# A change to a kernel

A Trainium2 kernel in Tile for eight cores. Each change is traced through the code before it is run; then its result is given, and at the end why.

## The inputs

From the reference program:

~~~python
D_MODEL = 1024
BATCH = 1
SEQ = 256
DEPTH = 1
MEM_LEN = 256
CONV_W = 512
CONV_WIDTH = 3
ATT_HEADS = 8
ATT_DH = 64
ATT_W = ATT_HEADS * ATT_DH
MOBA_BLOCK = 256
MOBA_TOPK = 3
Q_CHUNK = 16
MEM_HEADS = 4
MEM_DH = 128
MEM_W = MEM_HEADS * MEM_DH
NUM_BUCKETS = 32
MAX_EXACT = NUM_BUCKETS // 2
MAX_DISTANCE = 1024
D_FF = 2816
FFN_CONV_WIDTH = 3
N_BRANCHES = 3
RMS_EPS = 1e-6
NEG = -1e30
IN_SPLITS = [CONV_W, CONV_W, CONV_W, ATT_W, ATT_W, ATT_W, MEM_W, D_MODEL, D_MODEL, D_MODEL]
IN_COLS = sum(IN_SPLITS)
IN_OFFSETS = list(np.cumsum(IN_SPLITS)[:-1])
kernel_name = "hybrid_conv_moba_mem_gated_block"
_drawn_inputs = setup_float32
def setup_float32(seed: int = 0) -> dict:
    key = jax.random.key(0)
    ks = jax.random.split(key, 20)
    def nrm(k, shape, scale):
        return jax.random.normal(k, shape, jnp.float32) * scale
    def gain(k):
        return 1.0 + nrm(k, (DEPTH, D_MODEL), 0.05)
    return {
        "x": nrm(ks[0], (BATCH, SEQ, D_MODEL), 1.0),
        "mem": nrm(ks[1], (BATCH, MEM_LEN, D_MODEL), 1.0),
        "rel_bias": nrm(ks[2], (NUM_BUCKETS, ATT_HEADS), 0.5),
        "g_pre_mix": gain(ks[3]),
        "g_post_mix": gain(ks[4]),
        "g_pre_ffn": gain(ks[5]),
        "g_post_ffn": gain(ks[6]),
        "g_mem": gain(ks[7]),
        "w_in": nrm(ks[8], (DEPTH, D_MODEL, IN_COLS), D_MODEL ** -0.5),
        "b_gate": nrm(ks[9], (DEPTH, N_BRANCHES * D_MODEL), 0.01),
        "conv_mix_w": nrm(ks[10], (DEPTH, CONV_WIDTH, CONV_W), CONV_WIDTH ** -0.5),
        "w_conv_out": nrm(ks[11], (DEPTH, CONV_W, D_MODEL), CONV_W ** -0.5),
        "w_attn_out": nrm(ks[12], (DEPTH, ATT_W, D_MODEL), ATT_W ** -0.5),
        "w_mem_kv": nrm(ks[13], (DEPTH, D_MODEL, 2 * MEM_W), D_MODEL ** -0.5),
        "w_mem_out": nrm(ks[14], (DEPTH, MEM_W, D_MODEL), MEM_W ** -0.5),
        "w_out": nrm(ks[15], (DEPTH, D_MODEL, D_MODEL), D_MODEL ** -0.5),
        "w_up": nrm(ks[16], (DEPTH, D_MODEL, 2 * D_FF), D_MODEL ** -0.5),
        "ffn_conv_w": nrm(ks[17], (DEPTH, FFN_CONV_WIDTH, 2 * D_FF), FFN_CONV_WIDTH ** -0.5),
        "ffn_conv_b": nrm(ks[18], (DEPTH, 2 * D_FF), 0.01),
        "w_down": nrm(ks[19], (DEPTH, D_FF, D_MODEL), D_FF ** -0.5),
    }
def setup_float32(seed=0):
    import zlib
    import numpy as np
    out = dict(_drawn_inputs(seed))
    spreads = {}
    factors = {'g_mem': 8.0, 'b_gate': 8.0, 'ffn_conv_b': 6.877, 'rel_bias': 4.922}
    for name, (base, spread) in spreads.items():
        noise = np.random.default_rng([zlib.crc32(name.encode()), seed]).standard_normal(out[name].shape)
        drawn = base * np.exp(spread * noise) if base else spread * noise
        out[name] = __import__('jax').numpy.asarray(drawn.astype(out[name].dtype))
    for name, factor in factors.items():
        out[name] = (out[name] * factor).astype(out[name].dtype)
    return out
def setup_inputs():
    return {k: jnp.asarray(v).astype(jnp.bfloat16) for k, v in setup_float32(0).items()}
~~~

## The kernel

This version passes the check below.

~~~python
import numpy as np
import ml_dtypes
from concourse import mybir
import concourse.bass as bass
from concourse.libnrt import TRN2_NUM_CORES_PER_NODE, PhysicalAddress, get_dma_mask_from_physical, logical_to_physical_core_id
BF = mybir.dt.bfloat16
F32 = mybir.dt.float32
I32 = mybir.dt.int32
ALU = mybir.AluOpType
ACTF = mybir.ActivationFunctionType
AX = mybir.AxisListType
ALL = ("core_a", "core_b", "hbm")
GROUPS = [list(range(8))]
BUCKET_START = [0, 1, 2, 3, 4, 5, 6, 7, 8, 9, 10, 11, 12, 13, 14, 15, 16, 21, 27, 35, 46, 59, 77, 99, 128, 166, 216, 256]
EPS = 1e-6
LNEXP = "natural_log_exp_and_others"
def input_shard_spec():
    return {
        "rel_bias": (None, ALL),
        "mem": (None, None, "hbm"),
        "g_mem": (None, "hbm"),
        "w_mem_kv": (None, "hbm", None),
        "w_out": (None, ALL, None),
        "w_down": (None, ALL, None),
    }
def _pair_plan(node):
    phys_of = [logical_to_physical_core_id(c, node, trn_type="TRN2") for c in range(TRN2_NUM_CORES_PER_NODE)]
    return {src: (phys_of[c ^ 1], get_dma_mask_from_physical(src, phys_of[c ^ 1])) for c, src in enumerate(phys_of)}
def _bucket_table():
    c = np.zeros((33, 384), np.float32)
    dist = 255 - np.arange(384)
    for b in range(27):
        c[b] = (dist >= BUCKET_START[b]) & (dist < BUCKET_START[b + 1])
    c[32] = dist < 0
    return c.astype(ml_dtypes.bfloat16)
def kernel(tc, ins, outs):
    engines = {mybir.EngineType.PE, mybir.EngineType.SP, mybir.EngineType.DVE, mybir.EngineType.Activation, mybir.EngineType.Pool}
    with (
        tc.sbuf_pool(name="sb", bufs=1) as sb,
        tc.tile_pool(name="ps", bufs=7, space=bass.MemoryType.PSUM) as ps,
        tc.tile_pool(name="pw", bufs=1, space=bass.MemoryType.PSUM) as pw,
        tc.manual_schedule(engines=engines),
    ):
        _body(tc, ins, outs, sb, ps, pw)
def _body(tc, ins, outs, sb, ps, pw):
    nc = tc.nc
    out = outs[0]
    x, mem = ins["x"], ins["mem"]
    w_in = ins["w_in"]
    table = nc.inline_tensor(_bucket_table(), name="bucket_table")
    def bank(dt=F32):
        return ps.tile([128, 512 if dt == F32 else 1024], dt, name="bank", tag="bank")
    def after(inst, dep, why):
        tc.add_manual_dep(
            inst.ins, dep.ins.name, mybir.DependencyInfo(mybir.DependencyClass.Sync, mybir.DependencyReason.DATA), reason=why
        )
    x_sb = sb.tile([128, 2, 1024], BF, name="x_sb")
    mem_sb = sb.tile([128, 2, 512], BF, name="mem_sb")
    relb = sb.tile([33, 1], BF, name="relb")
    oh = sb.tile([33, 384], BF, name="oh")
    pm = sb.tile([32, 128], BF, name="pm")
    pf = sb.tile([8, 352], BF, name="pf")
    zeros = sb.tile([128, 512], BF, name="zeros")
    nc.vector.memset(zeros[:], 0.0)
    nc.vector.memset(relb[32:33, :], -1e30)
    nc.vector.memset(pm[:], 0.0)
    for t in range(2):
        nc.sync.dma_start(out=x_sb[:, t, :], in_=x[0, t * 128:(t + 1) * 128, :])
    nc.scalar.preload_act_table_set(LNEXP)
    nc.gpsimd.dma_start(out=pm[8:12, :], in_=ins["g_mem"][0].rearrange("(k p) -> k p", p=128))
    nc.gpsimd.dma_start(out=relb[0:32, :], in_=ins["rel_bias"][:, :])
    nc.gpsimd.dma_start(out=oh[:], in_=table[:, :])
    nc.scalar.dma_start(out=pm[0:8, :], in_=ins["g_pre_mix"][0].rearrange("(k p) -> k p", p=128))
    nc.scalar.dma_start(out=mem_sb[:], in_=mem[0].rearrange("(t p) c -> p t c", p=128))
    pid = nc.sync.partition_id()
    gpid = nc.gpsimd.partition_id()
    head = pid // 2
    phalf = nc.tensor.partition_id() % 2
    ones = sb.tile([128, 128], F32, name="ones")
    nc.vector.memset(ones[:], 1.0)
    ident = sb.tile([128, 128], BF, name="ident")
    nc.gpsimd.affine_select(
        out=ident[:], in_=ones[:], compare_op=ALU.is_equal, fill=0.0, base=0, pattern=[[-1, 128]], channel_multiplier=1
    )
    nc.gpsimd.dma_start(out=pm[16:19, :], in_=ins["b_gate"][0].rearrange("(b c) -> b c", b=3)[:, bass.ds(gpid * 128, 128)])
    nc.gpsimd.dma_start(out=pm[19:22, 64:128], in_=ins["conv_mix_w"][0, :, bass.ds(gpid * 64, 64)])
    flip = sb.tile([128, 128], BF, name="flip")
    nc.gpsimd.affine_select(
        out=flip[:], in_=ones[:], compare_op=ALU.is_equal, fill=0.0, base=-127, pattern=[[1, 128]], channel_multiplier=1
    )
    eps1 = sb.tile([128, 1], F32, name="eps1")
    nc.vector.memset(eps1[:], EPS)
    eps4 = sb.tile([128, 1], F32, name="eps4")
    nc.vector.memset(eps4[:], 4 * EPS)
    bones = sb.tile([128, 128], F32, name="bones")
    nc.vector.memset(bones[:], 1.0 / 1024)
    b3 = bones[:].rearrange("p (j q) -> p j q", q=4)
    warm_ps = pw.tile([128, 512], F32, name="warm_ps")
    def warm(n, cols=512):
        for _ in range(n):
            nc.tensor.matmul(warm_ps[:, 0:cols], lhsT=zeros[:, 0:128], rhs=zeros[:, 0:cols], start=True, stop=True)
    def load_in(dst, col, n, step=64):
        return nc.sync.dma_start(
            out=dst, in_=w_in[0, :, bass.ds(pid * step + col, n)].rearrange("(k p) c -> p k c", p=128)
        )
    def load_pair(dst, base, gap):
        for s in range(2):
            load_in(dst[:, :, s * 64:s * 64 + 64], base + s * gap, 64)
    wmkv = sb.tile([128, 2, 4, 128], BF, name="wmkv")
    for s in range(2):
        nc.sync.dma_start(
            out=wmkv[:, s], in_=ins["w_mem_kv"][0, :, bass.ds(head * 128 + 512 * s, 128)].rearrange("(k p) c -> p k c", p=128)
        )
    wqk = sb.tile([128, 8, 128], BF, name="wqk")
    load_pair(wqk[:], 1536, 512)
    wg = sb.tile([128, 3, 4, 256], BF, name="wg")
    def load_gate(b):
        rows = w_in[0, bass.ds((pid % 2) * 512, 512), bass.ds(head * 256 + 3584 + 1024 * b, 256)]
        return nc.sync.dma_start(out=wg[:, b], in_=rows.rearrange("(k p) c -> p k c", p=128))
    load_gate(0)
    wcvv = sb.tile([128, 8, 128], BF, name="wcvv")
    load_in(wcvv[:, :, 0:64], 1024, 64)
    for k in range(0, 8, 4):
        rows = w_in[0, k * 128:(k + 4) * 128, bass.ds(pid * 64 + 2560, 64)]
        nc.sync.dma_start(out=wcvv[:, k:k + 4, 64:128], in_=rows.rearrange("(k p) c -> p k c", p=128))
    wccb = sb.tile([128, 8, 128], BF, name="wccb")
    ldc = load_in(wccb[:, :, 0:64], 0, 64)
    load_in(wccb[:, :, 64:128], 512, 64)
    wqm = sb.tile([128, 8, 128], BF, name="wqm")
    ldq = nc.sync.dma_start(out=wqm[:], in_=w_in[0, :, bass.ds(head * 128 + 3072, 128)].rearrange("(k p) c -> p k c", p=128))
    load_gate(1)
    load_gate(2)
    wab = sb.tile([128, 8, 128], BF, name="wab")
    for i, nm in enumerate(("w_attn_out", "w_conv_out")):
        nc.sync.dma_start(
            out=wab[i * 64:(i + 1) * 64], in_=ins[nm][0, :, bass.ds(pid * 128, 128)].rearrange("(r p) c -> p r c", p=64)
        )
    ag1 = sb.tile([128, 8, 256], BF, name="ag1")
    ag2 = sb.tile([128, 8, 128], BF, name="ag2")
    ssr = sb.tile([128, 2], F32, name="ssr")
    kvr = sb.tile([128, 2, 256], BF, name="kvr")
    grcv = sb.tile([128, 3, 256], BF, name="grcv")
    branches = tc.collective(replica_groups=GROUPS, shared_outs=[ag1[:], ag2[:], ssr[:], kvr[:], grcv[:]], sems=11)
    cc = branches.__enter__()
    plans = [_pair_plan(node) for node in range(2)]
    def to_partner(pairs, sem, done):
        for arm in tc.SwitchCoreId([mybir.EngineType.Pool], n=(1 if plans[0] == plans[1] else 4) * TRN2_NUM_CORES_PER_NODE):
            core, mask = plans[arm.node_id_4 & 1][arm.pa.phys]
            pa = PhysicalAddress.from_phys(core)
            for dst, src in pairs:
                to = bass.Dst(dst, rid=pa.rid, pnc=pa.pnc, write_sem=sem.sem)
                cc.remote_dma_fused([bass.RemoteDMATransfer(dma_engine_mask=mask, srcs=[src], dsts=[to])], local_sem=done)
            cc.wait_inc(done, len(pairs) * bin(mask).count("1"), acquire_for_writing=[src for _, src in pairs])
        cc.wait_inc(sem, len(pairs) * bin(plans[0][0][1]).count("1"), acquire=[dst for dst, _ in pairs])
    def to_all(dst, src, sem, done):
        inc = cc.remote_dma_broadcast_einops(dst, src, remote_sem=sem, repeat="R p f -> S p R f", local_sem=done)
        cc.wait_inc(done, nc.gpsimd.remote_dma_broadcast_local_sem_inc, acquire_for_writing=[src])
        cc.wait_inc(sem, inc, acquire=[dst])
    junk = sb.tile([128, 1024], BF, name="junk")
    junk2 = sb.tile([128, 1024], BF, name="junk2")
    def rsqrt1(v, n, name, scale=1.0, eps=None):
        y = sb.tile([128, n], F32, name=name + "_y")
        nc.scalar.activation(y[:], v, ACTF.Abs_reciprocal_sqrt, scale=scale, bias=(eps1 if eps is None else eps)[:])
        return y
    def rsqrt(v, n, name, scale=1.0, eps=None):
        ln = sb.tile([128, n], F32, name=name + "_ln")
        y = sb.tile([128, n], F32, name=name + "_y")
        nc.scalar.activation(ln[:], v, ACTF.Ln, scale=scale, bias=(eps1 if eps is None else eps)[:])
        nc.scalar.activation(y[:], ln[:], ACTF.Exp, scale=-0.5)
        return y
    ssa = sb.tile([128, 2], F32, name="ssa")
    ssb = sb.tile([128, 2], F32, name="ssb")
    sse = [sb.tile([128, 1], F32, name=f"sse{t}") for t in range(2)]
    xn = sb.tile([128, 2, 1024], BF, name="xn")
    rx = []
    for t in range(2):
        nc.scalar.activation(junk[:, 0:512], x_sb[:, t, 0:512], ACTF.Square, accum_out=ssa[:, t:t + 1])
        nc.vector.scalar_tensor_tensor(
            junk2[:, 0:512], x_sb[:, t, 512:1024], 1.0, x_sb[:, t, 512:1024], op0=ALU.mult, op1=ALU.mult, accum_out=ssb[:, t:t + 1]
        )
        nc.vector.tensor_scalar(sse[t][:], ssb[:, t:t + 1], 1.0 / 1024, EPS, op0=ALU.mult, op1=ALU.add)
        rx.append(rsqrt(ssa[:, t:t + 1], 1, f"rx{t}", scale=1.0 / 1024, eps=sse[t]))
    warm(5)
    pcol = sb.tile([128, 32], F32, name="pcol")
    pb = bank(BF)
    nc.tensor.transpose(pb[:, 0:12], pm[0:12, :], ident[0:12, 0:12])
    warm(1)
    warm(1, 128)
    pmT = [bank(BF), bank(BF)]
    for t in range(2):
        for k in range(4):
            nc.tensor.transpose(
                pmT[k // 2][:, (k % 2) * 256 + t * 128:(k % 2) * 256 + t * 128 + 128], mem_sb[:, t, k * 128:(k + 1) * 128], ident[:]
            )
    hT = sb.tile([128, 8, 256], BF, name="hT")
    memT = sb.tile([128, 4, 256], BF, name="memT")
    def evac_T(dst, k, src, gofs, eng):
        g = pcol[:, gofs + k:gofs + k + 1]
        if eng == 0:
            return nc.vector.tensor_scalar(dst[:, k, :], src, g, None, op0=ALU.mult)
        else:
            return nc.scalar.activation(dst[:, k, :], src, ACTF.Copy, scale=g)
    nc.vector.tensor_scalar(xn[:, 0, :], x_sb[:, 0, :], rx[0][:], None, op0=ALU.mult)
    nc.vector.tensor_copy(pcol[:, 0:12], pb[:, 0:12])
    nc.vector.tensor_scalar(xn[:, 1, :], x_sb[:, 1, :], rx[1][:], None, op0=ALU.mult)
    for k in range(4):
        evac_T(memT, k, pmT[k // 2][:, (k % 2) * 256:(k % 2) * 256 + 256], 8, k // 2)
    spot = [(0, 0), (0, 1), (1, 0), (1, 1), (2, 0), (2, 1), (2, 2), (3, 0)]
    pth = [bank(BF) for _ in range(4)]
    def turn(t):
        for k, (b, i) in enumerate(spot):
            nc.tensor.transpose(
                pth[b][:, i * 256 + t * 128:i * 256 + t * 128 + 128], xn[:, t, k * 128:(k + 1) * 128], ident[:]
            )
    turn(0)
    tb = bank()
    nc.tensor.matmul(tb[0:1, 0:384], lhsT=relb[:], rhs=oh[:], start=True, stop=True)
    trow = sb.tile([1, 384], BF, name="trow")
    nc.scalar.copy(trow[:], tb[0:1, 0:384])
    toep = sb.tile([128, 256], BF, name="toep_sb")
    row = trow[:]
    nc.gpsimd.dma_start(out=toep[:], in_=bass.AP(row.tensor, row.offset, [list(row.ap[0]), [1, 128], [1, 256]]))
    turn(1)
    for k, (b, i) in enumerate(spot):
        ev = evac_T(hT, k, pth[b][:, i * 256:i * 256 + 256], 0, b % 2)
        if k == 1:
            after(ldc, ev, "queue behind the bias table")
    pkv = bank()
    for s in range(2):
        for k in range(4):
            nc.tensor.matmul(
                pkv[:, s * 256:s * 256 + 256], lhsT=wmkv[:, s, k, :], rhs=memT[:, k, :],
                start=(k == 0 and s == 0), stop=(k == 3), skip_group_check=(s == 1),
            )
    ssm = sb.tile([128, 2], F32, name="ssm")
    for t in range(2):
        nc.scalar.activation(junk[:, 0:512], mem_sb[:, t, :], ACTF.Square, accum_out=ssm[:, t:t + 1])
    kvs = sb.tile([128, 2, 256], BF, name="kvs")
    lastkv = nc.vector.tensor_copy(kvs[:].rearrange("p s m -> p (s m)"), pkv[:])
    after(ldq, lastkv, "leave the DMA queues to the exchange")
    to_partner([(kvr[:], kvs[:]), (ssr[:], ssm[:])], cc.sems[2], cc.sems[5])
    def proj(w, rhs=None, n=256):
        p = bank()
        for k in range(8):
            nc.tensor.matmul(
                p[:, 0:n], lhsT=w[:, k, :], rhs=hT[:, k, :] if rhs is None else rhs(k), start=(k == 0), stop=(k == 7)
            )
        return p
    hq = sb.tile([128, 8, 128], BF, name="hq")
    nc.gpsimd.tensor_copy(hq[:], hT[:, :, bass.ds((gpid % 2) * 128, 128)])
    src1 = sb.tile([128, 256], BF, name="src1")
    src2 = sb.tile([128, 128], BF, name="src2")
    def by_tile(ap):
        return ap.rearrange("p (t s a) -> p s t a", t=2, a=16)
    def by_token(ap):
        return ap.rearrange("p (s t a) -> p s t a", t=2, a=16)
    def tiled(ap):
        return ap.rearrange("p (s t a) -> p t s a", t=2, a=16)
    hflat = hT[:].rearrange("p k n -> p (k n)")
    gs = sb.tile([128, 3, 256], BF, name="gs")
    def gate_half(dst, b, own, part=range(4)):
        place = phalf if own else 1 - phalf
        for k in part:
            nc.tensor.matmul(
                dst, lhsT=wg[:, b, k, bass.ds(place * 128, 128)],
                rhs=tiled(hflat[:, bass.ds(phalf * 1024 + k * 256, 256)]), start=(k == 0), stop=(k == 3),
            )
    pqk = proj(wqk)
    qT = sb.tile([64, 256], BF, name="qT")
    kT = sb.tile([64, 256], BF, name="kT")
    nc.vector.tensor_scalar(qT[:], pqk[0:64, 0:256], 0.125, None, op0=ALU.mult)
    nc.scalar.copy(kT[:], pqk[64:128, 0:256])
    pg = bank()
    gate_half(pg[:, 0:256], 0, False)
    gate_half(warm_ps[:, 0:256], 0, True)
    nc.scalar.copy(gs[:, 0, :], pg[:, 0:256])
    pb = bank(BF)
    nc.tensor.transpose(pb[:, 0:32], pm[:], ident[0:32, 0:32])
    nc.vector.tensor_copy(pcol[:, 12:32], pb[:, 12:32])
    ctaps = sb.tile([128, 3, 64], BF, name="ctaps")
    for j in range(3):
        nc.gpsimd.tensor_scalar(ctaps[64:128, j, :], ident[64:128, 64:128], pcol[64:128, 19 + j:20 + j], None, op0=ALU.mult)
    to_partner([(grcv[:, 0, :], gs[:, 0, :])], cc.sems[4], cc.sems[9])
    vsum = sb.tile([128, 256], BF, name="vsum")
    nc.gpsimd.tensor_tensor(vsum[:], kvs[:, 1, :], kvr[:, 1, :], op=ALU.add)
    for s in range(2):
        nc.gpsimd.dma_start(out=pf[4 * s:4 * s + 3, :], in_=ins["ffn_conv_w"][0, :, bass.ds(gpid * 352 + 2816 * s, 352)])
        nc.gpsimd.dma_start(out=pf[4 * s + 3:4 * s + 4, :], in_=ins["ffn_conv_b"][:, bass.ds(gpid * 352 + 2816 * s, 352)])
    for base, pattern, mult in ((0, [[-4, 32], [0, 4]], 1), (3, [[4, 32], [0, 4]], -1)):
        nc.gpsimd.affine_select(
            out=b3, in_=b3, compare_op=ALU.is_ge, fill=0.0, base=base, pattern=pattern, channel_multiplier=mult
        )
    sp = [bank(), bank()]
    nc.tensor.matmul(sp[0][:, 0:128], lhsT=flip[:], rhs=toep[:, 128:256], start=True, stop=False)
    nc.tensor.matmul(sp[1][:, 0:256], lhsT=flip[:], rhs=toep[:, :], start=True, stop=False)
    nc.tensor.matmul(sp[0][:, 0:128], lhsT=qT[:, 0:128], rhs=kT[:, 0:128], start=False, stop=True)
    nc.tensor.matmul(sp[1][:, 0:256], lhsT=qT[:, 128:256], rhs=kT[:, :], start=False, stop=True)
    pcvv = proj(wcvv)
    pkm = [bank(), bank()]
    for t in range(2):
        for part in (kvs, kvr):
            nc.tensor.matmul(
                pkm[t][:, 0:128], lhsT=part[:, 0, t * 128:(t + 1) * 128], rhs=ident[:], start=(part is kvs), stop=(part is kvr)
            )
    nmx = sb.tile([128, 2], F32, name="nmx")
    nc.vector.reduce_max(nmx[:, 0:1], sp[0][:, 0:128], axis=AX.X, negate=True)
    nc.vector.reduce_max(nmx[:, 1:2], sp[1][:, 0:256], axis=AX.X, negate=True)
    sst = sb.tile([128, 2], F32, name="sst")
    nc.vector.tensor_tensor(sst[:], ssm[:], ssr[:], op=ALU.add)
    pr = sb.tile([128, 384], BF, name="pr")
    den = sb.tile([128, 2], F32, name="den")
    nc.scalar.activation(pr[:, 0:128], sp[0][:, 0:128], ACTF.Exp, bias=nmx[:, 0:1], accum_out=den[:, 0:1])
    nc.scalar.activation(pr[:, 128:384], sp[1][:, 0:256], ACTF.Exp, bias=nmx[:, 1:2], accum_out=den[:, 1:2])
    rm = rsqrt(sst[:], 2, "rm", scale=1.0 / 1024)
    vT = sb.tile([64, 256], BF, name="vT")
    nc.vector.tensor_copy(vT[:], pcvv[64:128, 0:256])
    pccb = proj(wccb)
    bgate_half = sb.tile([128, 3], F32, name="bgate_half")
    nc.vector.tensor_scalar(bgate_half[:], pcol[:, 16:19], 0.5, None, op0=ALU.mult)
    rden = sb.tile([128, 2], F32, name="rden")
    nc.vector.reciprocal(rden[:], den[:])
    prn = sb.tile([128, 384], BF, name="prn")
    nc.vector.tensor_scalar(prn[:, 0:128], pr[:, 0:128], rden[:, 0:1], None, op0=ALU.mult)
    nc.vector.tensor_scalar(prn[:, 128:384], pr[:, 128:384], rden[:, 1:2], None, op0=ALU.mult)
    km = sb.tile([128, 2, 128], BF, name="km")
    nc.vector.tensor_scalar(km[:, 0, :], pkm[0][:, 0:128], rm[:, 0:1], None, op0=ALU.mult)
    nc.scalar.activation(km[:, 1, :], pkm[1][:, 0:128], ACTF.Copy, scale=rm[:, 1:2])
    cvT = sb.tile([128, 256], F32, name="cvT")[64:128, :]
    nc.scalar.copy(cvT, pcvv[0:64, 0:256])
    pv = bank(BF)
    for t in range(2):
        nc.tensor.transpose(pv[:, t * 64:t * 64 + 64], vT[:, t * 128:(t + 1) * 128], ident[0:64, 0:64])
    pqm = proj(wqm, rhs=lambda k: hq[:, k, :], n=128)
    pkT = bank(BF)
    for t in range(2):
        nc.tensor.transpose(pkT[:, t * 128:(t + 1) * 128], km[:, t, :], ident[:])
    cbT = sb.tile([128, 256], F32, name="cbT")[64:128, :]
    nc.scalar.copy(cbT, pccb[0:64, 0:256])
    qmT = sb.tile([128, 128], BF, name="qmT")
    nc.scalar.activation(qmT[:], pqm[:, 0:128], ACTF.Copy, scale=128 ** -0.5)
    u = sb.tile([128, 256], BF, name="u")[64:128, :]
    nc.vector.tensor_tensor(u, pccb[64:128, 0:256], cvT, op=ALU.mult)
    v_sb = sb.tile([128, 2, 64], BF, name="v_sb")
    nc.vector.tensor_copy(v_sb[:].rearrange("p t c -> p (t c)"), pv[:, 0:128])
    mkT = sb.tile([128, 256], BF, name="mkT")
    nc.vector.tensor_copy(mkT[:], pkT[:, 0:256])
    pp = bank(BF)
    for i in range(3):
        nc.tensor.transpose(pp[:, i * 128:i * 128 + 128], prn[:, i * 128:i * 128 + 128], ident[:])
    pT = sb.tile([128, 384], BF, name="pT")
    nc.vector.tensor_copy(pT[:], pp[:, 0:384])
    puc = bank()
    ucv = puc[64:128, 0:256]
    nc.tensor.matmul(ucv, lhsT=ctaps[64:128, 2, :], rhs=u, start=True, stop=False)
    nc.tensor.matmul(ucv[:, 1:256], lhsT=ctaps[64:128, 1, :], rhs=u[:, 0:255], start=False, stop=False)
    nc.tensor.matmul(ucv[:, 2:256], lhsT=ctaps[64:128, 0, :], rhs=u[:, 0:254], start=False, stop=True)
    sm = bank()
    nc.tensor.matmul(sm[:, 0:256], lhsT=qmT[:], rhs=mkT[:], start=True, stop=True)
    po = bank()
    nc.tensor.matmul(po[0:64, 0:256], lhsT=v_sb[:, 0, :], rhs=pT[:, 0:256], start=True, stop=False)
    nc.tensor.matmul(po[0:64, 128:256], lhsT=v_sb[:, 1, :], rhs=pT[:, 256:384], start=False, stop=True)
    last0 = nc.scalar.copy(src1[0:64, 0:256], po[0:64, 0:256])
    nmmx = sb.tile([128, 1], F32, name="nmmx")
    nc.vector.reduce_max(nmmx[:], sm[:, 0:256], axis=AX.X, negate=True)
    mp = sb.tile([128, 256], BF, name="mp")
    mden = sb.tile([128, 1], F32, name="mden")
    nc.scalar.activation(mp[:], sm[:, 0:256], ACTF.Exp, bias=nmmx[:], accum_out=mden[:])
    last1 = nc.vector.tensor_tensor(src1[64:128, 0:256], ucv, cbT, op=ALU.mult)
    to_all(ag1[:], src1[:], cc.sems[0], cc.sems[6])
    pg = [bank(), bank()]
    gate_half(pg[0][:, 0:256], 1, False)
    gate_half(pg[1][:, 0:256], 2, False)
    nc.scalar.copy(gs[:, 1, :], pg[0][:, 0:256])
    pmv = bank(BF)
    mv = sb.tile([128, 256], BF, name="mv")
    for t in range(2):
        nc.tensor.transpose(pmv[:, t * 128:(t + 1) * 128], vsum[:, t * 128:(t + 1) * 128], ident[:])
    for t in range(2):
        nc.scalar.activation(mv[:, t * 128:(t + 1) * 128], pmv[:, t * 128:(t + 1) * 128], ACTF.Copy, scale=rm[:, t:t + 1])
    mrd = sb.tile([128, 1], F32, name="mrd")
    nc.vector.reciprocal(mrd[:], mden[:])
    mpn = sb.tile([128, 256], BF, name="mpn")
    nc.vector.tensor_scalar(mpn[:], mp[:], mrd[:], None, op0=ALU.mult)
    lastg = nc.vector.tensor_copy(gs[:, 2, :], pg[1][:, 0:256])
    mpp = bank(BF)
    for t in range(2):
        nc.tensor.transpose(mpp[:, t * 128:(t + 1) * 128], mpn[:, t * 128:(t + 1) * 128], ident[:])
    nc.scalar.preload_act_table_set("exp_and_others")
    mpT = sb.tile([128, 256], BF, name="mpT")
    nc.vector.tensor_copy(mpT[:], mpp[:, 0:256])
    to_partner([(grcv[:, 1:3, :], gs[:, 1:3, :])], cc.sems[3], cc.sems[8])
    pom = bank()
    for t in range(2):
        nc.tensor.matmul(
            pom[:, 0:128], lhsT=mv[:, t * 128:(t + 1) * 128], rhs=mpT[:, t * 128:(t + 1) * 128], start=(t == 0), stop=(t == 1)
        )
    gown = [warm_ps, bank()]
    gate_half(gown[0][:, 256:512], 1, True)
    gate_half(gown[1][:, 0:256], 2, True)
    last2 = nc.vector.tensor_copy(src2[:], pom[:, 0:128])
    to_all(ag2[:], src2[:], cc.sems[1], cc.sems[7])
    branches.__exit__(None, None, None)
    wmo = sb.tile([128, 4, 128], BF, name="wmo")
    nc.sync.dma_start(
        out=wmo[:], in_=ins["w_mem_out"][0, :, bass.ds(pid * 128, 128)].rearrange("(m p) c -> p m c", p=128)
    )
    x_own = sb.tile([128, 256], BF, name="x_own")
    ld = nc.sync.dma_start(out=x_own[:], in_=x[0, bass.ds(pid * 32, 32), :].rearrange("t (b c) -> (t b) c", b=4))
    after(ld, lastg, "leave the DMA queues to the exchange")
    wo = sb.tile([128, 1024], BF, name="wo")
    ld = nc.sync.dma_start(out=wo[:], in_=ins["w_out"][0])
    after(ld, last2, "leave the DMA queues to the gather")
    wu = sb.tile([128, 2, 8, 352], BF, name="wu")
    def load_up(s, k0, k1):
        return nc.sync.dma_start(
            out=wu[:, s, k0:k1],
            in_=ins["w_up"][0, k0 * 128:k1 * 128, bass.ds(pid * 352 + 2816 * s, 352)].rearrange("(k p) c -> p k c", p=128),
        )
    gvec = {}
    def load_gain(nm):
        gvec[nm] = sb.tile([128, 256], BF, name=nm)
        src = ins[nm][0].rearrange("(b c) -> b c", b=4).unsqueeze(0).to_broadcast([32, 4, 256])
        nc.sync.dma_start(out=gvec[nm][:], in_=src)
    ld = load_up(0, 0, 4)
    after(ld, last2, "leave the DMA queues to the gather")
    load_gain("g_post_mix")
    load_gain("g_pre_ffn")
    mg = sb.tile([128, 3, 256], BF, name="mg")
    mT = sb.tile([128, 256], BF, name="mT")
    ya, yb, yc = [[bank(), bank()] for _ in range(3)]
    tg = sb.tile([128, 3, 256], F32, name="tg")
    gsum = sb.tile([128, 3, 256], BF, name="gsum")
    sx = sb.tile([128, 1], F32, name="sx")
    tok = [slice(t * 128, (t + 1) * 128) for t in range(2)]
    for t in range(2):
        for r in range(8):
            for p, y in ((0, yb), (64, ya)):
                nc.tensor.matmul(
                    y[t][:, 0:128], lhsT=wab[p:p + 64, r, :], rhs=tiled(ag1[p:p + 64, r, 0:256])[:, t],
                    start=(r == 0), stop=(r == 7),
                )
    for t in range(2):
        for hh in range(2):
            for m in range(4):
                nc.tensor.matmul(
                    yc[t][:, 0:128].rearrange("p (s a) -> p s a", a=16)[:, hh * 4:(hh + 1) * 4, :], lhsT=wmo[:, m, :],
                    rhs=tiled(ag2[:, 2 * m + hh, :])[:, t], start=(m == 0), stop=(m == 3),
                )
    for b in range(3):
        nc.vector.tensor_tensor(gsum[:, b, :], gown[b // 2][:, (b % 2) * 256:(b % 2) * 256 + 256], grcv[:, b, :], op=ALU.add)
        nc.scalar.activation(tg[:, b, :], gsum[:, b, :], ACTF.Tanh, bias=bgate_half[:, b:b + 1], scale=0.5)
    def gated(b, y, t):
        nc.vector.scalar_tensor_tensor(mg[:, b, tok[t]], tg[:, b, tok[t]], 1.0, y[t][:, 0:128], op0=ALU.add, op1=ALU.mult)
    def joined(eng, dst, b, t):
        eng.tensor_tensor(dst[:, tok[t]], mg[:, 0, tok[t]], mg[:, b, tok[t]], op=ALU.add)
    for t in range(2):
        gated(0, ya, t)
        gated(1, yb, t)
    joined(nc.vector, mg[:, 0, :], 1, 0)
    gated(2, yc, 0)
    joined(nc.vector, mT, 2, 0)
    joined(nc.vector, mg[:, 0, :], 1, 1)
    gated(2, yc, 1)
    joined(nc.vector, mT, 2, 1)
    warm(3)
    def scatter(src, name, order):
        dst = [sb.tile([128, 8, 128], BF, name=f"{name}_a2a{j}") for j in range(2)]
        with tc.collective(replica_groups=GROUPS, shared_outs=[d[:] for d in dst], sems=2) as cc:
            for j, t in order:
                inc = cc.remote_dma_broadcast_einops(
                    dst[j][t * 64:(t + 1) * 64], src[t][:, j, :], remote_sem=cc.sems[j],
                    rearrange="R (S a) (b c) -> S (a b) R c", sizes=dict(b=4),
                )
            for j in range(2):
                cc.wait_inc(cc.sems[j], 2 * inc, acquire=[dst[j][:]])
        return dst
    def total(dst, j):
        acc = bank()
        for r in range(8):
            nc.tensor.matmul(acc[:, 0:128], lhsT=ident[:], rhs=dst[j][:, r, :], start=(r == 0), stop=(r == 7))
        return acc[:, 0:128]
    def split(w):
        return w.rearrange("p (b j c) -> p j b c", b=4, j=2)
    def evac(dst, src, j, place):
        nc.vector.tensor_copy(dst[:, j, 0:256], src[0][:, place * 256:place * 256 + 256])
        return nc.scalar.copy(dst[:, j, 256:512], src[1][:, place * 256:place * 256 + 256])
    zs = [sb.tile([128, 2, 512], BF, name=f"zs{t}") for t in range(2)]
    pz = [[[bank(), bank()] for _ in range(2)], [[bank(), bank()]] * 2]
    for t in range(2):
        for j in range(2):
            for i in range(2):
                nc.tensor.matmul(
                    pz[t][j][i][:, t * j * 256:t * j * 256 + 256], lhsT=mT[:, tok[t]], rhs=split(wo[:])[:, j, 2 * i:2 * i + 2],
                    start=True, stop=True,
                )
    for t in range(2):
        for j in range(2):
            lastz = evac(zs[t], pz[t][j], j, t * j)
    nc.vector.scalar_tensor_tensor(
        junk2[:, 0:256], x_own[:], 1.0, x_own[:], op0=ALU.mult, op1=ALU.mult, accum_out=sx[:]
    )
    warm(2)
    ld = load_up(1, 0, 4)
    after(ld, lastz, "leave the DMA queues to the scatter")
    load_up(0, 4, 8)
    load_up(1, 4, 8)
    load_gain("g_post_ffn")
    zd = scatter(zs, "z", [(0, 0), (1, 0), (0, 1), (1, 1)])
    nc.scalar.preload_act_table_set("abs_reciprocal_sqrt_and_small")
    cols = [slice(j * 128, (j + 1) * 128) for j in range(2)]
    st = sb.tile([128, 2, 3], F32, name="st")
    pfc = sb.tile([128, 3, 8], F32, name="pfc")
    pb = bank(BF)
    for i in range(3):
        m = 128 if i < 2 else 96
        nc.tensor.transpose(pb[0:m, i * 8:i * 8 + 8], pf[:, i * 128:i * 128 + m], ident[0:8, 0:8])
    nc.vector.tensor_copy(pfc[:].rearrange("p i j -> p (i j)")[:, 0:16], pb[:, 0:16])
    nc.vector.tensor_copy(pfc[0:96, 2, :], pb[0:96, 16:24])
    taps = sb.tile([96, 3, 96], BF, name="taps")
    for j in range(3):
        nc.vector.tensor_scalar(taps[:, j, :], ident[0:96, 0:96], pfc[0:96, 2, 4 + j:5 + j], None, op0=ALU.mult)
    px = bank()
    nc.tensor.matmul(px[:, 0:1], lhsT=bones[:], rhs=sx[:], start=True, stop=True)
    xe = sb.tile([128, 1], F32, name="xe")
    nc.vector.tensor_scalar(xe[:], px[:, 0:1], EPS, None, op0=ALU.add)
    warm(2)
    gx = sb.tile([128, 256], F32, name="gx")
    nc.vector.tensor_tensor(gx[:], x_own[:], gvec["g_post_mix"][:], op=ALU.mult)
    xg = sb.tile([128, 256], F32, name="xg")
    nc.vector.tensor_tensor(xg[:], x_own[:], gvec["g_pre_ffn"][:], op=ALU.mult)
    zg = sb.tile([128, 256], F32, name="zg")
    for j, c in enumerate(cols):
        z = total(zd, j)
        nc.vector.tensor_tensor(zg[:, c], z, gvec["g_post_mix"][:, c], op=ALU.mult)
        nc.vector.scalar_tensor_tensor(
            junk2[:, c], z, 2.0, gx[:, c], op0=ALU.mult, op1=ALU.mult, accum_out=st[:, j, 2:3]
        )
        if j == 0:
            nc.scalar.activation(junk[:, 256:384], zg[:, c], ACTF.Square, accum_out=st[:, j, 1:2])
        nc.scalar.activation(junk[:, c], z, ACTF.Square, accum_out=st[:, j, 0:1])
    c = cols[1]
    nc.vector.scalar_tensor_tensor(
        junk2[:, 256:384], zg[:, c], 1.0, zg[:, c], op0=ALU.mult, op1=ALU.mult, accum_out=st[:, 1, 1:2]
    )
    zgg = sb.tile([128, 256], F32, name="zgg")
    nc.vector.tensor_tensor(zgg[:], zg[:], gvec["g_pre_ffn"][:], op=ALU.mult)
    warm(2)
    tot = bank()
    for j in range(2):
        nc.tensor.matmul(tot[:, 0:3], lhsT=bones[:], rhs=st[:, j, :], start=(j == 0), stop=(j == 1))
    warm(5)
    rz = rsqrt1(tot[:, 0:1], 1, "rz", eps=eps4)
    v1 = sb.tile([128, 1], F32, name="v1")
    nc.vector.tensor_scalar(v1[:], tot[:, 1:2], rz[:], tot[:, 2:3], op0=ALU.mult, op1=ALU.add)
    r1 = rsqrt1(v1[:], 1, "r1", scale=rz[:], eps=xe)
    nc.scalar.preload_act_table_set("gelu_apprx_tanh_and_others")
    x1 = sb.tile([128, 256], F32, name="x1")
    x1g = sb.tile([128, 256], F32, name="x1g")
    for c in cols:
        nc.vector.scalar_tensor_tensor(x1g[:, c], zgg[:, c], rz[:], xg[:, c], op0=ALU.mult, op1=ALU.add)
    h2 = sb.tile([128, 256], BF, name="h2")
    for c in cols:
        nc.vector.tensor_scalar(h2[:, c], x1g[:, c], r1[:], None, op0=ALU.mult)
    h2e = [sb.tile([128, 4, 32], BF, name=f"h2s{hf}") for hf in range(2)]
    h2s = [h2e[0][:, 0:2], h2e[0][:, 2:4], h2e[1][:]]
    h2T = [sb.tile([128, 8, n], BF, name=f"h2T{n}{i}") for i, n in enumerate((64, 64, 128))]
    for hf in range(2):
        ph2 = bank(BF)
        nc.tensor.transpose(ph2[:, 0:128], h2[:, hf * 128:(hf + 1) * 128], ident[:])
        lasth = nc.vector.tensor_copy(h2e[hf][:], ph2[:, 0:128].rearrange("p (q b) -> p b q", b=4))
    with tc.collective(replica_groups=GROUPS, shared_outs=[h[:] for h in h2T], sems=3) as cc:
        incs = [
            cc.remote_dma_broadcast_einops(
                h2T[hf][:], h2s[hf].rearrange("p b q -> p (b q)"), remote_sem=cc.sems[hf], repeat="R p f -> S p R f"
            )
            for hf in range(3)
        ]
        for hf in range(3):
            cc.wait_inc(cc.sems[hf], incs[hf], acquire=[h2T[hf][:]])
    nc.vector.scalar_tensor_tensor(x1[:], zg[:], rz[:], x_own[:], op0=ALU.mult, op1=ALU.add)
    wd = sb.tile([128, 3, 1024], BF, name="wd")
    ld = nc.sync.dma_start(out=wd[:, 0:2, :], in_=ins["w_down"][0, 0:256, :].rearrange("(i p) c -> p i c", p=128))
    after(ld, lasth, "leave the DMA queues to the gather")
    nc.sync.dma_start(out=wd[0:96, 2, :], in_=ins["w_down"][0, 256:352, :])
    warm(5)
    h2v = [h[:].rearrange("p r (b q) -> p r b q", q=32) for h in h2T]
    fT = sb.tile([128, 3, 256], BF, name="fT")
    def up(p, i, s, piece):
        m = 128 if i < 2 else 96
        chunks = ((0, 2), (4, 6), (1, 3, 5, 7))[piece]
        for b, k in enumerate(chunks):
            nc.tensor.matmul(
                p[0:m, 0:256], lhsT=wu[:, s, k, i * 128:i * 128 + m], rhs=h2v[piece][:, :, b, :],
                start=(k == 0), stop=(k == 7),
            )
    def conv(p, i, s):
        m = 128 if i < 2 else 96
        c = [pfc[0:m, i, 4 * s + j:4 * s + j + 1] for j in range(4)]
        uv = sb.tile([128, 256], F32, name=f"uv{i}{s}")
        nc.scalar.activation(uv[0:m, :], p[0:m, 0:256], ACTF.Identity, bias=c[3], scale=c[2])
        if s == 1:
            far = sb.tile([128, 256], F32, name=f"far{i}")
            nc.scalar.activation(far[0:m, 0:254], p[0:m, 0:254], ACTF.Copy, scale=c[0])
        nc.vector.scalar_tensor_tensor(uv[0:m, 1:256], p[0:m, 0:255], c[1], uv[0:m, 1:256], op0=ALU.mult, op1=ALU.add)
        if s == 1:
            nc.gpsimd.tensor_tensor(uv[0:m, 2:256], uv[0:m, 2:256], far[0:m, 0:254], op=ALU.add)
        else:
            nc.vector.scalar_tensor_tensor(uv[0:m, 2:256], p[0:m, 0:254], c[0], uv[0:m, 2:256], op0=ALU.mult, op1=ALU.add)
        return uv
    def gelu(uv, i):
        m = 128 if i < 2 else 96
        ga = sb.tile([128, 256], F32, name=f"ga{i}")
        nc.scalar.activation(ga[0:m, :], uv[0:m, :], ACTF.Gelu_apprx_tanh)
        return ga
    def product(i, uu, ga):
        nc.gpsimd.tensor_tensor(by_tile(fT[:, i, :]), by_token(ga[:]), by_token(uu[1][:]), op=ALU.mult)
    uus = []
    pus = [[bank(), bank()] for _ in range(2)]
    for piece in range(2):
        for s in range(2):
            up(pus[0][s], 0, s, piece)
    for s in range(2):
        up(pus[1][s], 1, s, 0)
    for s in range(2):
        up(pus[0][s], 0, s, 2)
    uus.append([conv(pus[0][s], 0, s) for s in range(2)])
    product(0, uus[0], gelu(uus[0][0], 0))
    for s in range(2):
        for piece in range(1, 3):
            up(pus[1][s], 1, s, piece)
    uus.append([conv(pus[1][s], 1, s) for s in range(2)])
    pu = [bank(), bank()]
    for s in range(2):
        for piece in range(3):
            up(pu[s], 2, s, piece)
    u2 = conv(pu[0], 2, 0)
    product(1, uus[1], gelu(uus[1][0], 1))
    ug = sb.tile([96, 256], BF, name="ug")
    nc.scalar.copy(ug[:], pu[1][0:96, 0:256])
    ga = gelu(u2, 2)
    pd = [[[bank(), bank()]] * 2, [[bank(), bank()] for _ in range(2)]]
    def down(i, hf, t):
        m = 128 if i < 2 else 96
        for h in range(2):
            place = (1 - hf) * t * 256
            nc.tensor.matmul(
                pd[hf][t][h][:, place:place + 256], lhsT=fT[0:m, i, t * 128:(t + 1) * 128],
                rhs=split(wd[0:m, i, :])[:, hf, 2 * h:2 * h + 2],
                start=(i == 0 and place == 0), stop=(i == 2), skip_group_check=(place > 0),
            )
    for t in range(2):
        down(0, 0, t)
    pc = bank()
    nc.tensor.matmul(pc[0:96, 0:256], lhsT=taps[:, 2, :], rhs=ug[:], start=True, stop=False)
    nc.tensor.matmul(pc[0:96, 1:256], lhsT=taps[:, 1, :], rhs=ug[:, 0:255], start=False, stop=False)
    nc.tensor.matmul(pc[0:96, 2:256], lhsT=taps[:, 0, :], rhs=ug[:, 0:254], start=False, stop=True)
    for t in range(2):
        down(0, 1, t)
    for t in range(2):
        nc.vector.scalar_tensor_tensor(
            by_tile(fT[0:96, 2, :])[:, :, t, :], by_token(pc[0:96, 0:256])[:, :, t, :], pfc[0:96, 2, 7:8],
            by_token(ga[0:96, :])[:, :, t, :], op0=ALU.add, op1=ALU.mult,
        )
    for t in range(2):
        down(1, 0, t)
    for t in range(2):
        down(2, 0, t)
    for t in range(2):
        down(1, 1, t)
    for t in range(2):
        down(2, 1, t)
    fs = [sb.tile([128, 2, 512], BF, name=f"fs{t}") for t in range(2)]
    for j in range(2):
        for t in range(2):
            evac(fs[t], pd[j][t], j, (1 - j) * t)
    nc.scalar.preload_act_table_set("abs_reciprocal_sqrt_and_small")
    warm(4)
    fd = scatter(fs, "f", [(0, 0), (0, 1), (1, 0), (1, 1)])
    ssf = sb.tile([128, 2], F32, name="ssf")
    fg = sb.tile([128, 256], F32, name="fg")
    for j, c in enumerate(cols):
        f = total(fd, j)
        nc.scalar.activation(junk[:, c], f, ACTF.Square, accum_out=ssf[:, j:j + 1])
        nc.vector.tensor_tensor(fg[:, c], f, gvec["g_post_ffn"][:, c], op=ALU.mult)
    tf = bank()
    for j in range(2):
        nc.tensor.matmul(tf[:, 0:1], lhsT=bones[:], rhs=ssf[:, j:j + 1], start=(j == 0), stop=(j == 1))
    rf = rsqrt1(tf[:, 0:1], 1, "rf")
    ob = sb.tile([128, 256], BF, name="ob")
    nc.vector.scalar_tensor_tensor(ob[:], fg[:], rf[:], x1[:], op0=ALU.mult, op1=ALU.add)
    parts = [slice(i * 32, (i + 1) * 32) for i in range(4)]
    og = [sb.tile([128, 8, 256], BF, name=f"og{i}") for i in range(4)]
    with tc.collective(replica_groups=GROUPS, shared_outs=[o[:] for o in og], sems=4) as cc:
        for i, sl in enumerate(parts):
            inc = cc.remote_dma_broadcast_einops(og[i][sl], ob[sl, :], remote_sem=cc.sems[i], repeat="R p f -> S p R f")
        for i in range(4):
            cc.wait_inc(cc.sems[i], inc, acquire=[og[i][:]])
    for i, sl in enumerate(parts):
        nc.sync.dma_start(out=out[0].rearrange("(r q) (b c) -> (q b) r c", q=32, b=4)[sl], in_=og[i][sl])
~~~

## The check

Each version is built for the chip and then run in the instruction-level simulator with its race detector on. The run must end, and the outputs must be finite and agree with the reference within bounds. A version can fail by a data race, a semaphore race, a deadlock, NaN or inf, wrong values, a read of memory that it has not written, or a refusal by the build. The simulator fills memory that was never written with NaN and refuses most reads of bytes that still belong to an earlier tile. Tile gives a tile its slot at its first write; tiles of one tag take their slots in the order in which the code first writes them, while other ready work may be reordered; a deadlock over slots is found when the kernel is built.

## Change 1, to the kernel above

~~~diff
--- before.py
+++ after.py
@@ -120,14 +120,12 @@
     load_gate(0)
     wcvv = sb.tile([128, 8, 128], BF, name="wcvv")
     load_in(wcvv[:, :, 0:64], 1024, 64)
-    for k in range(0, 8, 4):
-        rows = w_in[0, k * 128:(k + 4) * 128, bass.ds(pid * 64 + 2560, 64)]
-        nc.sync.dma_start(out=wcvv[:, k:k + 4, 64:128], in_=rows.rearrange("(k p) c -> p k c", p=128))
+    ldv = load_in(wcvv[:, :, 64:128], 2560, 64)
     wccb = sb.tile([128, 8, 128], BF, name="wccb")
-    ldc = load_in(wccb[:, :, 0:64], 0, 64)
-    load_in(wccb[:, :, 64:128], 512, 64)
+    load_in(wccb[:, :, 0:64], 0, 64)
+    ldc = load_in(wccb[:, :, 64:128], 512, 64)
     wqm = sb.tile([128, 8, 128], BF, name="wqm")
-    ldq = nc.sync.dma_start(out=wqm[:], in_=w_in[0, :, bass.ds(head * 128 + 3072, 128)].rearrange("(k p) c -> p k c", p=128))
+    nc.sync.dma_start(out=wqm[:], in_=w_in[0, :, bass.ds(head * 128 + 3072, 128)].rearrange("(k p) c -> p k c", p=128))
     load_gate(1)
     load_gate(2)
     wab = sb.tile([128, 8, 128], BF, name="wab")
@@ -203,6 +201,13 @@
     nc.vector.tensor_scalar(xn[:, 0, :], x_sb[:, 0, :], rx[0][:], None, op0=ALU.mult)
     nc.vector.tensor_copy(pcol[:, 0:12], pb[:, 0:12])
     nc.vector.tensor_scalar(xn[:, 1, :], x_sb[:, 1, :], rx[1][:], None, op0=ALU.mult)
+    tb = bank()
+    nc.tensor.matmul(tb[0:1, 0:384], lhsT=relb[:], rhs=oh[:], start=True, stop=True)
+    trow = sb.tile([1, 384], BF, name="trow")
+    nc.scalar.copy(trow[:], tb[0:1, 0:384])
+    toep = sb.tile([128, 256], BF, name="toep_sb")
+    row = trow[:]
+    nc.gpsimd.dma_start(out=toep[:], in_=bass.AP(row.tensor, row.offset, [list(row.ap[0]), [1, 128], [1, 256]]))
     for k in range(4):
         evac_T(memT, k, pmT[k // 2][:, (k % 2) * 256:(k % 2) * 256 + 256], 8, k // 2)
     spot = [(0, 0), (0, 1), (1, 0), (1, 1), (2, 0), (2, 1), (2, 2), (3, 0)]
@@ -213,31 +218,23 @@
                 pth[b][:, i * 256 + t * 128:i * 256 + t * 128 + 128], xn[:, t, k * 128:(k + 1) * 128], ident[:]
             )
     turn(0)
-    tb = bank()
-    nc.tensor.matmul(tb[0:1, 0:384], lhsT=relb[:], rhs=oh[:], start=True, stop=True)
-    trow = sb.tile([1, 384], BF, name="trow")
-    nc.scalar.copy(trow[:], tb[0:1, 0:384])
-    toep = sb.tile([128, 256], BF, name="toep_sb")
-    row = trow[:]
-    nc.gpsimd.dma_start(out=toep[:], in_=bass.AP(row.tensor, row.offset, [list(row.ap[0]), [1, 128], [1, 256]]))
     turn(1)
     for k, (b, i) in enumerate(spot):
         ev = evac_T(hT, k, pth[b][:, i * 256:i * 256 + 256], 0, b % 2)
-        if k == 1:
-            after(ldc, ev, "queue behind the bias table")
-    pkv = bank()
+        if k == 0:
+            after(ldv, ev, "queue behind the bias table")
+    pkv = [bank(), bank()]
     for s in range(2):
         for k in range(4):
-            nc.tensor.matmul(
-                pkv[:, s * 256:s * 256 + 256], lhsT=wmkv[:, s, k, :], rhs=memT[:, k, :],
-                start=(k == 0 and s == 0), stop=(k == 3), skip_group_check=(s == 1),
-            )
+            nc.tensor.matmul(pkv[s][:, 0:256], lhsT=wmkv[:, s, k, :], rhs=memT[:, k, :], start=(k == 0), stop=(k == 3))
+    kvs = sb.tile([128, 2, 256], BF, name="kvs")
+    nc.scalar.copy(kvs[:, 1, :], pkv[1][:, 0:256])
+    nc.vector.tensor_copy(kvs[:, 0, :], pkv[0][:, 0:256])
     ssm = sb.tile([128, 2], F32, name="ssm")
-    for t in range(2):
-        nc.scalar.activation(junk[:, 0:512], mem_sb[:, t, :], ACTF.Square, accum_out=ssm[:, t:t + 1])
-    kvs = sb.tile([128, 2, 256], BF, name="kvs")
-    lastkv = nc.vector.tensor_copy(kvs[:].rearrange("p s m -> p (s m)"), pkv[:])
-    after(ldq, lastkv, "leave the DMA queues to the exchange")
+    nc.vector.scalar_tensor_tensor(
+        junk2[:, 0:512], mem_sb[:, 0, :], 1.0, mem_sb[:, 0, :], op0=ALU.mult, op1=ALU.mult, accum_out=ssm[:, 0:1]
+    )
+    nc.scalar.activation(junk[:, 0:512], mem_sb[:, 1, :], ACTF.Square, accum_out=ssm[:, 1:2])
     to_partner([(kvr[:], kvs[:]), (ssr[:], ssm[:])], cc.sems[2], cc.sems[5])
     def proj(w, rhs=None, n=256):
         p = bank()
@@ -268,12 +265,11 @@
     pqk = proj(wqk)
     qT = sb.tile([64, 256], BF, name="qT")
     kT = sb.tile([64, 256], BF, name="kT")
-    nc.vector.tensor_scalar(qT[:], pqk[0:64, 0:256], 0.125, None, op0=ALU.mult)
+    ev = nc.vector.tensor_scalar(qT[:], pqk[0:64, 0:256], 0.125, None, op0=ALU.mult)
+    after(ldc, ev, "queue behind the exchange")
     nc.scalar.copy(kT[:], pqk[64:128, 0:256])
     pg = bank()
     gate_half(pg[:, 0:256], 0, False)
-    gate_half(warm_ps[:, 0:256], 0, True)
-    nc.scalar.copy(gs[:, 0, :], pg[:, 0:256])
     pb = bank(BF)
     nc.tensor.transpose(pb[:, 0:32], pm[:], ident[0:32, 0:32])
     nc.vector.tensor_copy(pcol[:, 12:32], pb[:, 12:32])
@@ -295,6 +291,8 @@
     nc.tensor.matmul(sp[1][:, 0:256], lhsT=flip[:], rhs=toep[:, :], start=True, stop=False)
     nc.tensor.matmul(sp[0][:, 0:128], lhsT=qT[:, 0:128], rhs=kT[:, 0:128], start=False, stop=True)
     nc.tensor.matmul(sp[1][:, 0:256], lhsT=qT[:, 128:256], rhs=kT[:, :], start=False, stop=True)
+    nc.scalar.copy(gs[:, 0, :], pg[:, 0:256])
+    gate_half(warm_ps[:, 0:256], 0, True, range(2))
     pcvv = proj(wcvv)
     pkm = [bank(), bank()]
     for t in range(2):
@@ -302,6 +300,7 @@
             nc.tensor.matmul(
                 pkm[t][:, 0:128], lhsT=part[:, 0, t * 128:(t + 1) * 128], rhs=ident[:], start=(part is kvs), stop=(part is kvr)
             )
+    gate_half(warm_ps[:, 0:256], 0, True, range(2, 4))
     nmx = sb.tile([128, 2], F32, name="nmx")
     nc.vector.reduce_max(nmx[:, 0:1], sp[0][:, 0:128], axis=AX.X, negate=True)
     nc.vector.reduce_max(nmx[:, 1:2], sp[1][:, 0:256], axis=AX.X, negate=True)
@@ -319,11 +318,11 @@
     nc.vector.tensor_scalar(bgate_half[:], pcol[:, 16:19], 0.5, None, op0=ALU.mult)
     rden = sb.tile([128, 2], F32, name="rden")
     nc.vector.reciprocal(rden[:], den[:])
+    km = sb.tile([128, 2, 128], BF, name="km")
+    nc.vector.tensor_scalar(km[:, 0, :], pkm[0][:, 0:128], rm[:, 0:1], None, op0=ALU.mult)
     prn = sb.tile([128, 384], BF, name="prn")
     nc.vector.tensor_scalar(prn[:, 0:128], pr[:, 0:128], rden[:, 0:1], None, op0=ALU.mult)
     nc.vector.tensor_scalar(prn[:, 128:384], pr[:, 128:384], rden[:, 1:2], None, op0=ALU.mult)
-    km = sb.tile([128, 2, 128], BF, name="km")
-    nc.vector.tensor_scalar(km[:, 0, :], pkm[0][:, 0:128], rm[:, 0:1], None, op0=ALU.mult)
     nc.scalar.activation(km[:, 1, :], pkm[1][:, 0:128], ACTF.Copy, scale=rm[:, 1:2])
     cvT = sb.tile([128, 256], F32, name="cvT")[64:128, :]
     nc.scalar.copy(cvT, pcvv[0:64, 0:256])
@@ -334,12 +333,12 @@
     pkT = bank(BF)
     for t in range(2):
         nc.tensor.transpose(pkT[:, t * 128:(t + 1) * 128], km[:, t, :], ident[:])
-    cbT = sb.tile([128, 256], F32, name="cbT")[64:128, :]
-    nc.scalar.copy(cbT, pccb[0:64, 0:256])
     qmT = sb.tile([128, 128], BF, name="qmT")
     nc.scalar.activation(qmT[:], pqm[:, 0:128], ACTF.Copy, scale=128 ** -0.5)
     u = sb.tile([128, 256], BF, name="u")[64:128, :]
     nc.vector.tensor_tensor(u, pccb[64:128, 0:256], cvT, op=ALU.mult)
+    cbT = sb.tile([128, 256], F32, name="cbT")[64:128, :]
+    nc.scalar.copy(cbT, pccb[0:64, 0:256])
     v_sb = sb.tile([128, 2, 64], BF, name="v_sb")
     nc.vector.tensor_copy(v_sb[:].rearrange("p t c -> p (t c)"), pv[:, 0:128])
     mkT = sb.tile([128, 256], BF, name="mkT")
@@ -364,7 +363,7 @@
     nc.vector.reduce_max(nmmx[:], sm[:, 0:256], axis=AX.X, negate=True)
     mp = sb.tile([128, 256], BF, name="mp")
     mden = sb.tile([128, 1], F32, name="mden")
-    nc.scalar.activation(mp[:], sm[:, 0:256], ACTF.Exp, bias=nmmx[:], accum_out=mden[:])
+    lastm = nc.scalar.activation(mp[:], sm[:, 0:256], ACTF.Exp, bias=nmmx[:], accum_out=mden[:])
     last1 = nc.vector.tensor_tensor(src1[64:128, 0:256], ucv, cbT, op=ALU.mult)
     to_all(ag1[:], src1[:], cc.sems[0], cc.sems[6])
     pg = [bank(), bank()]
@@ -389,21 +388,22 @@
     mpT = sb.tile([128, 256], BF, name="mpT")
     nc.vector.tensor_copy(mpT[:], mpp[:, 0:256])
     to_partner([(grcv[:, 1:3, :], gs[:, 1:3, :])], cc.sems[3], cc.sems[8])
+    gown = [warm_ps, bank()]
+    gate_half(gown[0][:, 256:512], 1, True)
     pom = bank()
     for t in range(2):
         nc.tensor.matmul(
             pom[:, 0:128], lhsT=mv[:, t * 128:(t + 1) * 128], rhs=mpT[:, t * 128:(t + 1) * 128], start=(t == 0), stop=(t == 1)
         )
-    gown = [warm_ps, bank()]
-    gate_half(gown[0][:, 256:512], 1, True)
     gate_half(gown[1][:, 0:256], 2, True)
     last2 = nc.vector.tensor_copy(src2[:], pom[:, 0:128])
     to_all(ag2[:], src2[:], cc.sems[1], cc.sems[7])
     branches.__exit__(None, None, None)
     wmo = sb.tile([128, 4, 128], BF, name="wmo")
-    nc.sync.dma_start(
+    ld = nc.sync.dma_start(
         out=wmo[:], in_=ins["w_mem_out"][0, :, bass.ds(pid * 128, 128)].rearrange("(m p) c -> p m c", p=128)
     )
+    after(ld, lastm, "leave the DMA queues to the gather")
     x_own = sb.tile([128, 256], BF, name="x_own")
     ld = nc.sync.dma_start(out=x_own[:], in_=x[0, bass.ds(pid * 32, 32), :].rearrange("t (b c) -> (t b) c", b=4))
     after(ld, lastg, "leave the DMA queues to the exchange")
@@ -458,8 +458,8 @@
         gated(1, yb, t)
     joined(nc.vector, mg[:, 0, :], 1, 0)
     gated(2, yc, 0)
+    joined(nc.vector, mg[:, 0, :], 1, 1)
     joined(nc.vector, mT, 2, 0)
-    joined(nc.vector, mg[:, 0, :], 1, 1)
     gated(2, yc, 1)
     joined(nc.vector, mT, 2, 1)
     warm(3)
~~~

### Trace

1. The hunks, in the diff's order.
   - Loads: the upper half of `wcvv` becomes one DMA, `ldv`. `ldc` now names the second half of `wccb`. `ldq` loses its name.
   - `tb`, `trow` and the `toep` DMA move ahead of the `memT` evacuations and `turn(0)`.
   - `ldv` waits on the `hT` evacuation of k = 0. `pkv` becomes two banks. `kvs` is written half by ScalarE and half by VectorE. `ssm` column 0 moves to VectorE, using `junk2`.
   - `ldc` waits on the `qT` write. The own-half gate 0 matmuls and `nc.scalar.copy(gs[:, 0, :], pg[:, 0:256])` leave their old place.
   - That copy reappears after the four `sp` matmuls. The own half of gate 0 is split into `range(2)` and `range(2, 4)`, around `pcvv` and `pkm`.
   - `km[:, 0]` moves before `prn`, and `cbT` moves after `u`. `lastm` is named. `gown` half 1 moves before `pom`. The `wmo` load waits on `lastm`. Two `joined` calls swap.

2. Loads. `load_in(wcvv[:, :, 64:128], 2560, 64)` reads w_in columns `pid*64 + 2560`, 64 wide, with all 8 k blocks. The removed loop covered k = 0..3 and 4..7 at the same columns, so the bytes match. Could the SP queue stall in a cycle? `ldv` waits on `hT` k = 0, which needs `pth[0]`, `xn`, `pcol` and `x_sb`, all loaded earlier. `ldc` waits on `qT`, which needs `wqk`, queued ahead of `ldv`, and the `pkv` work, which needs `wmkv`, also ahead. `wqm`, gates 1 and 2 and `wab` follow `ldc`, and none of them feeds `qT`. No cycle.

3. Banks near `tb`. First writes now run pb, pmT0, pmT1, tb, pth0, pth1, pth2, pth3, against seven slots. pth3 is the eighth and needs one back. pb is released by `nc.vector.tensor_copy(pcol[:, 0:12], pb[:, 0:12])`, which waits on PE work already issued, and tb by `nc.scalar.copy(trow[:], ...)`. Neither depends on `turn(0)`. pkv[0] and pkv[1] are ninth and tenth, and pmT0, pmT1 and tb have readers earlier in the code. `relb` and `oh` are filled by DMAs and a memset above, and `toep` still follows `trow`. Closed.

4. `pkv`. Each s now has its own bank, with `start=(k == 0)` and `stop=(k == 3)`, so one group's start cannot clear the other's written bits. `kvs[:, 1, :]` comes from ScalarE and `kvs[:, 0, :]` from VectorE, 256 columns each, which covers both halves before the first `to_partner`. `ssm[:, 0:1]` comes from the VectorE accumulator and `ssm[:, 1:2]` from ScalarE. The operands are bf16 in SBUF starting at partition 0, in the form already used for `ssb`. Both sources are complete before that send in the code.

5. Gate 0 across the partner exchange. Who writes `gs[:, 0, :]` before its first read? The tile is made with `gs = sb.tile([128, 3, 256], BF, name="gs")`, and no memset touches it. The code after the change, in order:
   - `gate_half(pg[:, 0:256], 0, False)`
   - the `pb` transpose, the copy to `pcol[:, 12:32]`, the three `ctaps` operations
   - `to_partner([(grcv[:, 0, :], gs[:, 0, :])], cc.sems[4], cc.sems[9])`
   - `vsum`, the `pf` DMAs, the `bones` selects
   - four `sp` matmuls
   - `nc.scalar.copy(gs[:, 0, :], pg[:, 0:256])`

   No hunk contains the `to_partner` line: one hunk ends shortly after the `pcol` copy and the next begins within the `sp` matmuls. The call therefore stays in front of the copy.

6. Could another mechanism put the copy ahead of the send? Dependencies are tracked in program order. The send is recorded as a reader of `gs[:, 0, :]` with no prior writer, so it receives no wait on the ScalarE copy. The later copy is instead ordered behind the read, and `to_partner` itself has `acquire_for_writing=[src for _, src in pairs]`. No `after(...)` links the send to the copy. The Pool sequence sends, waits for `done`, then waits for the partner's arrival, all without the copy. `manual_schedule` names all five engines, so no engine reorders it.

7. What does the send read? 256 bf16 columns on 128 partitions of `gs` that nothing has written. `gs[:, 1:3]` is written still later and covers other bytes. The simulator holds NaN in such bytes. They would reach `grcv[:, 0, :]` and then `gsum[:, 0, :]`, `tg`, `mg` and `mT`, hence every output. Every core runs the same order, so both cores of each pair meet it on every schedule. The earliest event is the read itself.

8. Does that order make a hang first? The copy waits for the send, and the send waits for the partner's send, which waits for no copy. Pool goes on, and ScalarE is released. `pg` keeps its bank until the copy. First writes from there are pqk, pg, pb, sp0, sp1, pcvv, pkm0 and pkm1; the eighth finds the slot of pqk, released after `qT` and `kT`. No cycle.

9. Split own half in `warm_ps`. k = 0 has start, k = 1 continues, k = 2 and 3 come after `pkm`, and k = 3 stops. Between them PE writes only pcvv and pkm, in other banks, and no `warm` call intervenes. The later `gown[0][:, 256:512]` start clears that bank's bits after the group has finished. The Trainium skill's PSUM page says a start clears bits and leaves data, so columns 0:256 survive.

10. The remaining moves. `km[:, 0]` needs `rm` and `pkm[0]`, both issued before it. `cbT` after `u` still precedes `last1`, and its bank `pccb` depends on nothing later on PE. `pom` is now first written between the two `gown` halves, and `last2` follows. `lastm` depends only on loads ahead of `wmo` on SP. Swapping `joined(nc.vector, mg[:, 0, :], 1, 1)` with the `mT` join for t = 0 touches disjoint token slices. All close.

11. Weighing: one fault remains, certain on every core. The partner send of gate 0 takes its source before the only instruction that fills it. NaN in the outputs would be a consequence; the read of never-written SBUF is met first. The forecast is a failure as an uninitialised read.

Verdict before the run: it reads memory that it has not written, or goes out of bounds (chance of passing: 3 in 100).

### Result

The version read memory that it had not written, or went out of bounds.

~~~text
concourse.bass_interp.WorkerFailure: Worker process crashed during simulation: 1 (exit code 1), 6 (exit code 1), 7 (exit code 1)
Worker 1 raised RuntimeError: Attempt to read data for sbuf tensor gs_663 (id: 52) accessed memory that's uninitialized
(The other workers' errors are in this exception's `raised`, and on stderr.)
~~~

## Trying a fix

Steps 5 to 7 found it: the tensor `gs_663` of worker 1's message is the `gs` whose columns `to_partner` sends before ScalarE fills them. The repair must put that copy before the send; no ScalarE instruction lies between both places, so that engine's order survives.

~~~diff
--- before.py
+++ after.py
@@ -271,4 +271,5 @@
     pg = bank()
     gate_half(pg[:, 0:256], 0, False)
+    nc.scalar.copy(gs[:, 0, :], pg[:, 0:256])
     pb = bank(BF)
     nc.tensor.transpose(pb[:, 0:32], pm[:], ident[0:32, 0:32])
@@ -292,5 +293,4 @@
     nc.tensor.matmul(sp[0][:, 0:128], lhsT=qT[:, 0:128], rhs=kT[:, 0:128], start=False, stop=True)
     nc.tensor.matmul(sp[1][:, 0:256], lhsT=qT[:, 128:256], rhs=kT[:, :], start=False, stop=True)
-    nc.scalar.copy(gs[:, 0, :], pg[:, 0:256])
     gate_half(warm_ps[:, 0:256], 0, True, range(2))
     pcvv = proj(wcvv)
~~~

The copy now precedes the send in program order, so the send waits for it and reads written bytes. It needs only `pg`, whose matmuls stand directly above, and it frees that bank without waiting for the send; no tile is added. The split own half of gate 0 stays behind the `sp` matmuls. What remains is a fault hidden later, in the reordered banks or the delayed loads; counting bank releases shows none, so a pass is likely. Chance of passing: 92 in 100.

The patched version passed the check.

The run confirms that the fault is cured: the send now waits for its producer, and the version passes (not run on a chip). It adds no more order than needed. It gives up only the copy's later place in the code; since no ScalarE instruction lay between the two places, that engine's order is unchanged, and the split own half of gate 0 stays. The change's other hunks were tested together, so none is proven alone.

## Why change 1 failed

The rule is that a dependency follows the order of the code: in straight code, of the writers of its bytes, a read gets a wait from Tile only on those that stand before it. The check counts a read of memory never written as a failure, the message reports such a read of `gs`, and the order stands in the code. Before the change the copy stood ahead of `to_partner`, which gave the send its producer.

A chip would be harmed too (not run): by the code the partner would receive whatever bytes SBUF held, add them into `gsum[:, 0, :]`, and carry them into `tg` and the outputs.

The trace in hindsight. The forecast was right. Step 5 decided it: it set the unmoved send between the old and the new place of the copy and found no other writer of `gs[:, 0, :]`.

Step 6 says Pool "waits for `done`, then waits for the partner's arrival", and step 8 says "the send waits for the partner's send". Both phrases are false, without touching the finding: `cc.wait_inc` executes nothing by default and itself holds no engine; this core's later accesses of the buffers in `acquire=`, and its later writes of those in `acquire_for_writing=`, wait.

Step 10 says "`lastm` depends only on loads ahead of `wmo` on SP". That is false as well: through `mkT` and `km` it also needs `kvr` from the partner, and `pm` is loaded on the Pool and ScalarE queues. None of these waits for `wmo`, so the conclusion holds. The patched version's pass is consistent with what steps 2 and 3 conclude of `ldv`, `ldc` and the bank order near `tb`.

To carry over. When a change moves an instruction that fills a buffer, find every read of those bytes, sends included, and check that the writer each read needs still stands before it in the code, even where the read lies between two hunks.
